# A change to a kernel

A Trainium2 kernel in Tile for eight cores. Each change is traced through the code before it is run; then its result is given, and at the end why.

## The inputs

From the reference program:

~~~python
D_MODEL = 1024
BATCH = 1
SEQ = 1024
DEPTH = 1
D_LRU = 1024
LRU_HEADS = 16
LRU_BW = D_LRU // LRU_HEADS
RG_C = 8.0
CONV_K = 4
D_SSD = 1024
SSD_HEAD_DIM = 64
SSD_HEADS = D_SSD // SSD_HEAD_DIM
SSD_GROUPS = 4
SSD_STATE = 128
SSD_CHUNK = 128
SSD_CONV_DIM = D_SSD + 2 * SSD_GROUPS * SSD_STATE
D_MIX = D_LRU + D_SSD
IN_COLS = 2 * D_LRU + D_SSD + SSD_CONV_DIM + SSD_HEADS
MOE_GROUPS = 4
EXPERTS_PER_GROUP = 8
N_EXPERTS = MOE_GROUPS * EXPERTS_PER_GROUP
TOP_K = 2
D_EXPERT = 512
MOE_BLOCK = 128
EPS = 1e-6
kernel_name = "hybrid_rglru_ssd_hmoe_trunk"
~~~

## The kernel

This version passes the check below. Parts that the changes do not touch are left out, as marked.

~~~python
from concourse import mybir
import concourse.bass as bass
import concourse.tile as tile
from concourse.libnrt import PhysicalAddress, get_dma_mask_from_physical, logical_to_physical_core_id
A = mybir.ActivationFunctionType
OP = mybir.AluOpType
AX = mybir.AxisListType
BF = mybir.dt.bfloat16
FH = mybir.dt.float16
F32 = mybir.dt.float32
FR = mybir.dt.float32r
I32 = mybir.dt.int32
U32 = mybir.dt.uint32
ET = mybir.EngineType
WS = 256.0
GROUPS = [list(range(8))]
E8 = ("core_a", "core_b", "hbm")
P = 128
T = 1024
EPS = 1e-6
# ... lines 21 to 36 left out
def kernel(tc, ins, outs, dbg=None):
    nc = tc.nc
    V, S, PE, PO, SY = nc.vector, nc.scalar, nc.tensor, nc.gpsimd, nc.sync
    ins = {k: v[:] for k, v in ins.items()}
    out = outs[0][:]
# ... lines 42 to 50 stand in the diff
            t_ = psp.tile([P, n], dt, name=name, tag="sm", bufs=2)
            return t_
        part = nc.dram_tensor("part", [T, T], BF)
        h2all = nc.dram_tensor("h2all", [T, T], BF)
        def exch(dst, src, pattern, repeat=False):
            with tc.collective(replica_groups=GROUPS, shared_outs=[dst], sems=1) as cc:
                (recv,) = cc.sems
                kw = {"repeat" if repeat else "rearrange": pattern}
                inc = cc.remote_dma_broadcast_einops(dst, src, remote_sem=recv, **kw)
# ... lines 60 to 65 stand in the diff
                root = arm.logical - me
                phys = [logical_to_physical_core_id(root + r, arm.node_id_4, trn_type="TRN2") for r in range(8)]
                pa = PhysicalAddress.from_phys(phys[0], node_id=arm.node_id_4)
                masks = [get_dma_mask_from_physical(p_, phys[0]) for p_ in phys]
                cc.remote_dma(dst[:, me], src, remote_sem=recv, pid=pa.pnc, routing_id=pa.rid,
                              dma_engine_mask=masks[me])
                if me == 0:
                    cc.wait_inc(recv, sum(m.bit_count() for m in masks), acquire=[dst])
        def exch2(pairs, pattern):
            with tc.collective(replica_groups=GROUPS, shared_outs=[d_ for d_, _ in pairs], sems=len(pairs)) as cc:
                incs = [cc.remote_dma_broadcast_einops(d_, s_, remote_sem=cc.sems[j], rearrange=pattern)
                        for j, (d_, s_) in enumerate(pairs)]
                for j, (d_, s_) in enumerate(pairs):
                    cc.wait_inc(cc.sems[j], incs[j], acquire=[d_])
                trig = cc.last_trigger
            return trig
        def after(inst, trig):
            tc.add_manual_dep(inst.ins, trig.ins.name,
                              mybir.DependencyInfo(mybir.DependencyClass.Sync, mybir.DependencyReason.DATA))
        id32 = keep.tile([P, P], F32, name="id32")
        idb = keep.tile([P, P], BF, name="idb")
        idh = keep.tile([P, P], FH, name="idh")
        ones32 = keep.tile([P, P], F32, name="ones32")
# ... lines 89 to 93 left out
        neg_half = keep.tile([P, 8], F32, name="neg_half")
        V.memset(neg_half[:], -0.5)
        wg = keep.tile([P, 4, 8, 512], BF, name="wg")
        wu = keep.tile([P, 4, 8, 512], BF, name="wu")
        wout = keep.tile([P, 16, T], BF, name="wout")
# ... lines 99 to 102 left out
        rcl = keep.tile([P, 8, 130], F32, name="rcl")
# ... lines 104 to 106 left out
        xT = sx.tile([P, 8, T], BF, name="xT")
        s1cm = tc.sbuf_pool(name="s1", bufs=1)
        s1 = s1cm.__enter__()
        def big(name, dt=F32, w=T):
            t_ = s1.tile([P, w], dt, name=name, tag=name)
            return t_
        PO.memset(idb[:], 0.0)
        PO.affine_select(out=idb[:], in_=idb[:], compare_op=OP.not_equal, fill=1.0, base=0,
                         pattern=[[-1, P]], channel_multiplier=1)
        PO.memset(id32[:], 0.0)
        PO.affine_select(out=id32[:], in_=id32[:], compare_op=OP.not_equal, fill=1.0, base=0,
                         pattern=[[-1, P]], channel_multiplier=1)
        V.memset(ones32[:], 1.0)
        x2d = ins["x"][0]
        xns = []
        for tg in ("rr", "ii", "aa", "tt"):
# ... lines 123 to 153 stand in the diff
            SY.dma_start(out=vec[4:5, :], in_=ins["lru_conv_b"])
            SY.dma_start(out=vec[5:6, :], in_=ins["lru_ba"].rearrange("a h b -> a (h b)"))
            SY.dma_start(out=vec[6:7, :], in_=ins["lru_bx"].rearrange("a h b -> a (h b)"))
            SY.dma_start(out=vec[7:8, :], in_=ins["lru_lambda"])
            SY.dma_start(out=vec[8:9, :], in_=ins["lru_norm"])
# ... lines 159 to 181 stand in the diff
            SY.dma_start(out=wrb[:, :, 0:4], in_=ins["w_coarse"][0].rearrange("(p k) c -> p k c", k=8))
# ... lines 183 to 217 stand in the diff
            ptv = pt[:].rearrange("p (k t) -> p k t", k=8)
# ... lines 219 to 254 stand in the diff
        lsr = s1.tile([P, P], FR, name="lsr")
        PO.affine_select(out=upf[:], in_=ones32[:], compare_op=OP.is_ge, fill=0.0, base=0,
                         pattern=[[1, P]], channel_multiplier=-1)
        V.tensor_sub(lsr[:], ones32[:], upf[:])
        V.tensor_sub(upb[:], upf[:], id32[:])
        PO.iota(iotb[:], pattern=[[1, 256]], base=0, channel_multiplier=0, allow_small_or_imprecise_dtypes=True)
        PO.iota(iot[:], pattern=[[1, 8]], base=0, channel_multiplier=0, allow_small_or_imprecise_dtypes=True)
        PO.iota(info[:, :, :, 0], pattern=[[0, 8], [0, 4]], base=0, channel_multiplier=1,
                allow_small_or_imprecise_dtypes=True)
        PO.iota(info[:, :, :, 1], pattern=[[128, 8], [0, 4]], base=-int(BIG), channel_multiplier=0,
# ... lines 265 to 447 stand in the diff
            cs = slice(h * 512, (h + 1) * 512)
            hi = pay[:, 4 * h:4 * h + 4, 0:64].bitcast(BF)
            lo = pay[:, 4 * h:4 * h + 4, 64:128].bitcast(BF)
            yv = y[:, cs].rearrange("p (s t) -> p s t", s=4)
            S.activation(hi, yv, A.Copy, scale=vcol(ncol))
            S.activation(ysq[:, cs], y[:, cs], A.Square)
            V.scalar_tensor_tensor(lo, yv, vcol(ncol), hi, OP.mult, OP.subtract)
        def payload_b(pay, ysq):
            pq = ps1("pq")
            for s_ in range(8):
                PE.matmul(pq[:, 2 * s_:2 * s_ + 1], lhsT=ysq[:, s_ * P:(s_ + 1) * P], rhs=onesb[:, 0:1],
                          start=True, stop=True)
            q2 = pay[:, :, 128:130]
# ... lines 461 to 489 stand in the diff
        sdcm = tc.sbuf_pool(name="sd", bufs=1, side="right")
        sd = sdcm.__enter__()
        wdn = []
        def load_down(pool, g):
            wd_ = pool.tile([P, 4, T], BF, name=f"wdn{g}")
# ... lines 495 to 518 stand in the diff
            o = pw[:, hf * 512:(hf + 1) * 512]
            for r in range(8):
# ... lines 521 to 527 stand in the diff
        wmm(pwl, rcl, 0, 1)
        s1cm.__exit__(None, None, None)
        s3cm = tc.sbuf_pool(name="s3", bufs=1)
        s3 = s3cm.__enter__()
# ... lines 532 to 549 stand in the diff
        rs = s3.tile([P, 4], F32, name="rs")
        def mean_sq(j, rc):
            V.tensor_reduce(rs[:, j:j + 1], rc[:, :, 128:130].rearrange("p r f -> p f r"), axis=AX.XY, op=OP.add)
            V.tensor_scalar(rs[:, j:j + 1], rs[:, j:j + 1], 1.0 / T, EPS, OP.mult, OP.add)
            PO.tensor_tensor(rs[:, j:j + 1], rs[:, j:j + 1], neg_half[:, 0:1], OP.pow)
        mean_sq(0, rcl)
        x2 = s3.tile([P, T], F32, name="x2")
# ... lines 557 to 559 left out
        rs2 = s3.tile([P, 4], F32, name="rs2")
        jk = s3.tile([P, T], BF, name="jk", tag="hid0")
        for h in range(2):
            cs = slice(h * 512, (h + 1) * 512)
            V.scalar_tensor_tensor(x2[:, cs], pws[:, cs], rs[:, 1:2], x2[:, cs], OP.mult, OP.add)
            S.activation(jk[:, cs], x2[:, cs], A.Square, scale=1.0 / 32, accum_out=rs2[:, 2 + h:3 + h])
        def rsq_of(src2, dst, rows=slice(0, P)):
            V.tensor_scalar(dst, src2[:, 0:1], src2[:, 1:2], EPS, OP.add, OP.add)
# ... lines 568 to 573 stand in the diff
        x2T = s3.tile([P, 8, P], F32, name="x2T", tag="XT", bufs=2)
        x2v = x2[:].rearrange("p (d k) -> p d k", k=8)
        for q in range(2):
            pt = ps1("ptr")
# ... lines 578 to 621 left out
        V.tensor_add(o1[:], o1[:], o2[:])
        G = s3.tile([P, 8, 4], F32, name="G")
        V.tensor_tensor(G[:, :, 0:4], o1[:].unsqueeze(2).broadcast_to([P, 8, 4]),
# ... lines 625 to 630 stand in the diff
        V.tensor_scalar(pm[:], Mk[:], -BIG, BIG, OP.mult, OP.add)
        V.tensor_copy(info[:, :, :, 2], Wt[:, :, 0:4])
        V.tensor_sub(info[:, :, :, 3], Wt[:, :, 0:4], info[:, :, :, 2])
        ppos = ps1("ppos")
        pposv = ppos[:, 0:32].rearrange("p (r g) -> p r g", r=8)
        PE.matmul(pposv, lhsT=upb[:], rhs=Mk[:], start=True, stop=False)
# ... lines 637 to 679 left out
        def xpose(X, XT, b):
            Xv = X.rearrange("p (d k) -> p d k", k=8)
            pt = ps1("ptX", BF)
            ptv = pt[:].rearrange("p (k t) -> p k t", k=8)
# ... lines 684 to 740 left out
        msch = tc.manual_schedule(engines={ET.PE})
# ... lines 742 to 767 left out
        with tc.manual_schedule(engines={ET.PE}):
# ... lines 769 to 771 left out
        with tc.manual_schedule(engines={ET.PE}):
# ... lines 773 to 794 left out
        of = s3.tile([P, T], BF, name="of", tag="h2")
        jk = s3.tile([P, T], BF, name="jk2", tag="hid0")
# ... lines 797 to 800 left out
        rank = SY.partition_id()
        outv = out[0].rearrange("(r p) f -> p r f", p=P)
        xfs = []
        for h in range(2):
            xf = s3.tile([P, T], F32, name="xf", tag="XT", bufs=2)
# ... lines 806 to 818 stand in the diff
            rsq_of(rs2[rows, 2:4], rs2[rows, 1:2], rows)
        def scale_of(h):
            rows = half_rows(h)
            S.activation(of[rows, 0:512], xfs[h][rows, 0:512], A.Copy, scale=rs2[rows, 1:2])
            V.tensor_scalar(of[rows, 512:], xfs[h][rows, 512:], rs2[rows, 1:2], None, OP.mult)
        def send_of(h):
            rows = half_rows(h)
            to_rank0(fin, fin.sems[h], oall[rows], of[rows])
            with tc.If(rank == 0):
                SY.dma_start(out=outv[rows], in_=oall[rows])
        with tc.collective(replica_groups=GROUPS, shared_outs=[oall], sems=2) as fin:
            with tc.manual_schedule(engines={ET.PE, ET.DVE, ET.Activation}):
# ... lines 831 to 838 stand in the diff
                norm_of(1)
                scale_of(1)
            send_of(1)
        s3cm.__exit__(None, None, None)
        sdcm.__exit__(None, None, None)
# ... lines 844 to 847 left out
~~~

## The check

Each version is built for the chip and then run in the instruction-level simulator with its race detector on. The run must end, and the outputs must be finite and agree with the reference within bounds. A version can fail by a data race, a semaphore race, a deadlock, NaN or inf, wrong values, a read of memory that it has not written, or a refusal by the build. The simulator fills memory that was never written with NaN and refuses most reads of bytes that still belong to an earlier tile. Tile gives a tile its slot at its first write; tiles of one tag take their slots in the order in which the code first writes them, while other ready work may be reordered; a deadlock over slots is found when the kernel is built.

## Change 1, to the kernel above

~~~diff
--- before.py
+++ after.py
@@ -42,9 +42,13 @@
     pid = nc.partition_id()
     pk = tc.sbuf_pool(name="keep", bufs=1)
     with pk as keep, tc.psum_pool(name="ps", bufs=1) as psp:
-        def ps2(name, dt=F32):
+        turn = [0]
+        def ps2(name, dt=F32, m=None):
+            if m is None:
+                m = turn[0] % 3
+                turn[0] += 1
             n = 4096 // mybir.dt.size(dt)
-            t_ = psp.tile([P, n], dt, name=name, tag="mm", bufs=3)
+            t_ = psp.tile([P, n], dt, name=name, tag=f"m{m}", bufs=1)
             return t_
         def ps1(name, dt=F32):
             n = 2048 // mybir.dt.size(dt)
@@ -60,6 +64,20 @@
                 trig = cc.last_trigger
                 cc.wait_inc(recv, inc, acquire=[dst])
             return trig
+        def pair_swap(dst, src):
+            with tc.collective(replica_groups=GROUPS, shared_outs=[dst], sems=1, alternate_barrier_sems=True) as cc:
+                (recv,) = cc.sems
+                for arm in tc.SwitchCoreId([ET.Pool], n=128):
+                    me = arm.logical % 8
+                    two = [arm.logical ^ 1, arm.logical]
+                    phys = [logical_to_physical_core_id(r, arm.node_id_4, trn_type="TRN2") for r in two]
+                    tot = 0
+                    for p_ in phys:
+                        pa = PhysicalAddress.from_phys(p_, node_id=arm.node_id_4)
+                        cc.remote_dma(dst[:, me % 2], src, remote_sem=recv, pid=pa.pnc, routing_id=pa.rid,
+                                      dma_engine_mask=get_dma_mask_from_physical(int(arm) % 128, p_))
+                        tot += get_dma_mask_from_physical(p_, int(arm) % 128).bit_count()
+                    cc.wait_inc(recv, tot, acquire=[dst])
         def to_rank0(cc, recv, dst, src):
             for arm in tc.SwitchCoreId([ET.Pool], n=128):
                 me = arm.logical % 8
@@ -123,31 +141,43 @@
             xn_ = s1.tile([P, 2, T], BF, name="xn_" + tg, tag=tg)
             xns.append(xn_)
         w_in = ins["w_in"][0].rearrange("(p k) n -> p k n", k=8)
-        wraw = []
-        for b in range(6):
-            wr_ = s1.tile([P, 8, P], BF, name=f"wraw{b}", tag=f"w{b % 4}")
-            wraw.append(wr_)
+        c0 = pid * 128
+        half = pid // 2
+        g0 = half * 128 + (pid % 2) * 512
+        LX, XS, BC, GA, ZZ = range(5)
+        offs = {LX: c0, GA: c0 + 1024, ZZ: c0 + 2048, XS: c0 + 3072, BC: g0 + 4096}
+        wraw = {}
+        for b, tg in ((LX, "w0"), (BC, "w1"), (XS, "w2"), (GA, "w3"), (ZZ, "w4")):
+            wr_ = s1.tile([P, 8, P], BF, name=f"wraw{b}", tag=tg)
+            wraw[b] = wr_
         wdt = s1.tile([P, 8, 2], BF, name="wdt")
         nm = s1.tile([P, 8], BF, name="nm")
-        c0 = pid * 128
-        g0 = (pid // 2) * 128
-        LX, XS, BB, CC, GA, ZZ = range(6)
-        offs = {LX: c0, GA: c0 + 1024, ZZ: c0 + 2048, XS: c0 + 3072, BB: g0 + 4096, CC: g0 + 4608}
-        zero = s1.tile([P, P], BF, name="zero")
-        V.memset(zero[:], 0.0)
+        zero = s1.tile([P, T], BF, name="zero", tag="Lm")
         vec = s1.tile([32, P], BF, name="vec")
-        V.memset(vec[:], 0.0)
+        gwb = s1.tile([P, 2, P], BF, name="gwb")
+        dtb = s1.tile([P, 2], BF, name="dtb")
+        alb = s1.tile([P, 2], BF, name="alb")
+        wov = ins["w_out"][0].rearrange("(b p) n -> p b n", p=P)
         def load_w(b):
             SY.dma_start(out=wraw[b][:], in_=w_in[:, :, bass.ds(offs[b], P)])
+        def load_wout(q):
+            return SY.dma_start(out=wout[:, 4 * q:4 * q + 4, :], in_=wov[:, 4 * q:4 * q + 4, :])
+        def load_e(w, nme, g):
+            return SY.dma_start(out=w[:, g], in_=ins[nme][0][bass.ds(pid + 8 * g, 1)].rearrange(
+                "a (p k) n -> p (a k) n", k=8))
+        msch = tc.manual_schedule(engines={ET.PE, ET.DVE, ET.Activation})
+        msch.__enter__()
+        V.memset(vec[:], 0.0)
+        V.memset(gwb[:], 0.0)
+        V.memset(zero[:], 0.0)
         with nc.allow_non_contiguous_dma(reason="small strided loads"):
             SY.dma_start(out=nm[:], in_=ins["norm_mix"][0].rearrange("(p k) -> p k", k=8))
+            load_w(LX)
             for c in range(8):
-                if c == 4:
-                    load_w(LX)
                 SY.dma_start(out=xns[c // 2][:, c % 2, :], in_=x2d[c * P:(c + 1) * P, :])
             SY.dma_start(out=wdt[:], in_=w_in[:, :, bass.ds(pid * 2 + 5120, 2)])
-            for b in (XS, BB, CC):
-                load_w(b)
+            load_w(BC)
+            load_w(XS)
             scw = ins["ssd_conv_w"][0]
             scb = ins["ssd_conv_b"]
             SY.dma_start(out=vec[0:4, :], in_=ins["lru_conv_w"][0])
@@ -159,23 +189,17 @@
             SY.dma_start(out=vec[9:10, :], in_=ins["ssd_norm"])
             SY.dma_start(out=vec[10:14, :], in_=scw[:, bass.ds(c0, P)])
             SY.dma_start(out=vec[14:18, :], in_=scw[:, bass.ds(g0 + 1024, P)])
-            SY.dma_start(out=vec[18:22, :], in_=scw[:, bass.ds(g0 + 1536, P)])
             SY.dma_start(out=vec[22:23, :], in_=scb[:, bass.ds(c0, P)])
             SY.dma_start(out=vec[23:24, :], in_=scb[:, bass.ds(g0 + 1024, P)])
-            SY.dma_start(out=vec[24:25, :], in_=scb[:, bass.ds(g0 + 1536, P)])
             SY.dma_start(out=vec[25:26, :].rearrange("a (h p) -> a h p", h=2),
                          in_=ins["ssd_d"].unsqueeze(2).broadcast_to([1, 2, 64]))
-            dtb = s1.tile([P, 2], BF, name="dtb")
-            alb = s1.tile([P, 2], BF, name="alb")
             SY.dma_start(out=dtb[:], in_=ins["ssd_dt_bias"].broadcast_to([P, 2]))
             SY.dma_start(out=alb[:], in_=ins["ssd_a_log"].broadcast_to([P, 2]))
-            gwb = s1.tile([P, 2, P], BF, name="gwb", tag="Bh")
-            V.memset(gwb[:], 0.0)
+            load_w(GA)
+            load_w(ZZ)
             for j, nme in enumerate(("lru_wa", "lru_wx")):
                 for h in range(2):
                     SY.dma_start(out=gwb[64 * h:64 * h + 64, j, 64 * h:64 * h + 64], in_=ins[nme][0, h])
-            load_w(GA)
-            load_w(ZZ)
             SY.dma_start(out=nf[:], in_=ins["norm_ffn"][0].rearrange("(p k) -> p k", k=8))
             SY.dma_start(out=rbias[:, 0:4], in_=ins["b_coarse"].broadcast_to([P, 4]))
             SY.dma_start(out=rbias[:, 4:36], in_=ins["b_fine"].rearrange("a g e -> a (g e)").broadcast_to([P, 32]))
@@ -183,35 +207,24 @@
             for g in range(4):
                 SY.dma_start(out=wrb[:, :, 4 + 8 * g:12 + 8 * g],
                              in_=ins["w_fine"][0, g].rearrange("(p k) e -> p k e", k=8))
-            for hf in range(2):
-                SY.dma_start(out=wout[:, 8 * hf:8 * hf + 8, :],
-                             in_=ins["w_out"][0, 1024 * hf:1024 * hf + 1024].rearrange("(b p) n -> p b n", p=P))
-            for w, nme in ((wg, "w_gate"), (wu, "w_up")):
-                for g in range(4):
-                    SY.dma_start(out=w[:, g],
-                                 in_=ins[nme][0][bass.ds(pid + 8 * g, 1)].rearrange("a (p k) n -> p (a k) n", k=8))
             for r in range(8):
-                SY.dma_start(out=part[r * P:(r + 1) * P, :].rearrange("p (a f) -> p a f", f=P),
-                             in_=zero[:].unsqueeze(1).broadcast_to([P, 8, P]))
-        msch = tc.manual_schedule(engines={ET.PE})
-        msch.__enter__()
+                SY.dma_start(out=part[r * P:(r + 1) * P, :], in_=zero[:])
         nmf = s1.tile([P, 8], F32, name="nmf")
         V.tensor_scalar(nmf[:], nm[:], WS, None, OP.mult)
-        whi, wlo = {}, {}
+        whi, wlo, wts = {}, {}, {}
         def nm_b(n):
             return nmf[:].unsqueeze(2).broadcast_to([P, 8, n])
-        def prep_w(b, lo_eng=None):
+        def prep_w(b):
+            wt = s1.tile([P, 8, P], F32, name="wt", tag="cp")
+            wts[b] = wt
+            V.tensor_tensor(wt[:], wraw[b][:], nm_b(P), OP.mult)
             wh_ = s1.tile([P, 8, P], FH, name="wh_", tag="wh", bufs=5)
             whi[b] = wh_
-            if b in (BB, CC):
-                V.tensor_tensor(wh_[:], wraw[b][:], nm_b(P), OP.mult)
-                return
-            wt = s1.tile([P, 8, P], F32, name="wt", tag="xs")
-            V.tensor_tensor(wt[:], wraw[b][:], nm_b(P), OP.mult)
+            S.copy(wh_[:], wt[:])
+        def prep_lo(b, eng):
             wl_ = s1.tile([P, 8, P], BF, name="wl_", tag="wl", bufs=2)
             wlo[b] = wl_
-            S.copy(wh_[:], wt[:])
-            (lo_eng or PO).tensor_tensor(wl_[:], wt[:], wh_[:], OP.subtract)
+            eng.tensor_tensor(wl_[:], wts[b][:], whi[b][:], OP.subtract)
         ssq = s1.tile([P, 8], F32, name="ssq")
         def xpose_in(c):
             pt = ps1("ptx", BF)
@@ -219,36 +232,44 @@
             xv = xns[c // 2][:, c % 2, :].rearrange("p (d k) -> p d k", k=8)
             for k in range(8):
                 PE.transpose(ptv[:, k, :], xv[:, :, k], idb[:])
-            dst = xT[:, :, c * P:(c + 1) * P]
-            V.tensor_copy(dst, ptv)
-            junk = s1.tile([P, T], BF, name="junk", tag="Ch")
+            V.tensor_copy(xT[:, :, c * P:(c + 1) * P], ptv)
+        def sumsq(c):
+            junk = s1.tile([P, T], BF, name="junk", tag="bp")
             S.activation(junk[:], xns[c // 2][:, c % 2, :], A.Square, accum_out=ssq[:, c:c + 1])
-        def proj_half(b, pp, hf):
-            o = pp[:, hf * 512:(hf + 1) * 512]
+        def proj_half(b, o, hf):
             sl_ = slice(hf * 512, (hf + 1) * 512)
             both = b in wlo
             for k in range(8):
-                PE.matmul(o, lhsT=whi[b][:, k, :], rhs=xT[:, k, sl_], start=(k == 0), stop=(k == 7 and not both))
+                m_ = PE.matmul(o, lhsT=whi[b][:, k, :], rhs=xT[:, k, sl_], start=(k == 0), stop=(k == 7 and not both))
             if both:
                 for k in range(8):
-                    PE.matmul(o, lhsT=wlo[b][:, k, :], rhs=xT[:, k, sl_], start=False, stop=(k == 7))
-        st = {}
-        def proj(b, dst, between=None, after_=None):
-            pp = ps2("pp")
-            proj_half(b, pp, 0)
-            if between:
-                between()
-            proj_half(b, pp, 1)
-            if after_:
-                after_()
-            V.tensor_tensor(dst, pp[:], st["rb"][:], OP.mult)
-        for c in range(8):
-            xpose_in(c)
-            if c == 3:
-                prep_w(LX, V)
-        V.tensor_copy(idh[:], idb[:])
+                    m_ = PE.matmul(o, lhsT=wlo[b][:, k, :], rhs=xT[:, k, sl_], start=False, stop=(k == 7))
+            return m_
+        def half_tile(name, m):
+            t_ = ps2(name, m=m)
+            return t_[:, 0:512]
+        prep_w(LX)
+        xpose_in(0)
+        xpose_in(1)
+        prep_lo(LX, V)
+        sumsq(0)
+        sumsq(1)
+        xpose_in(2)
+        xpose_in(3)
+        sumsq(2)
+        sumsq(3)
         V.memset(onesb[:], 1.0)
         V.memset(epsc[:], 1e-30)
+        plx = ps2("plx", m=0)
+        proj_half(LX, plx[:, 0:512], 0)
+        for c in range(4, 8):
+            xpose_in(c)
+            sumsq(c)
+        rstd = s1.tile([P, 8], F32, name="rstd")
+        V.tensor_scalar(rstd[:], ssq[:], WS * WS / T, WS * WS * EPS, OP.mult, OP.add)
+        PO.tensor_tensor(rstd[:], rstd[:], neg_half[:], OP.pow)
+        proj_half(LX, plx[:, 512:], 1)
+        V.tensor_copy(idh[:], idb[:])
         onesr = s1.tile([P, P], FR, name="onesr")
         V.tensor_copy(onesr[:], ones32[:])
         upf = s1.tile([P, P], F32, name="upf")
@@ -265,183 +286,233 @@
                 allow_small_or_imprecise_dtypes=True)
         z3 = s1.tile([P, 3], F32, name="z3")
         V.memset(z3[:], 0.0)
-        lx = big("lx", F32, T + 4)
-        V.memset(lx[:, 0:3], 0.0)
-        def prelude():
-            rstd = s1.tile([P, 8], F32, name="rstd")
-            V.tensor_scalar(rstd[:], ssq[:], WS * WS / T, WS * WS * EPS, OP.mult, OP.add)
-            PO.tensor_tensor(rstd[:], rstd[:], neg_half[:], OP.pow)
-            dg = s1.tile([P, 8, P], F32, name="dg", tag="u")
-            V.tensor_tensor(dg[:], id32[:].unsqueeze(1).broadcast_to([P, 8, P]),
-                            rstd[:].unsqueeze(2).broadcast_to([P, 8, P]), OP.mult)
-            rb = s1.tile([P, T], F32, name="rb")
-            pb = ps2("pb")
-            for h in range(2):
-                PE.matmul(pb[:, h * 512:(h + 1) * 512], lhsT=ones32[:],
-                          rhs=dg[:].rearrange("p c t -> p (c t)")[:, h * 512:(h + 1) * 512], start=True, stop=True)
-            S.copy(rb[:], pb[:])
-            st.update(rb=rb, rstd=rstd)
-        proj(LX, lx[:, 3:3 + T], None, prelude)
-        rstd = st["rstd"]
+        wbc = s1.tile([P, 8, P], FH, name="wh_", tag="wh", bufs=5)
+        whi[BC] = wbc
+        V.tensor_tensor(wbc[:], wraw[BC][:], nm_b(P), OP.mult)
         prep_w(XS)
+        prep_lo(XS, PO)
+        dg = s1.tile([P, 8, P], F32, name="dg", tag="u")
+        V.tensor_tensor(dg[:], id32[:].unsqueeze(1).broadcast_to([P, 8, P]),
+                        rstd[:].unsqueeze(2).broadcast_to([P, 8, P]), OP.mult)
+        rb = s1.tile([P, T], F32, name="rb")
+        pb = ps2("pb", m=1)
+        for h in range(2):
+            PE.matmul(pb[:, h * 512:(h + 1) * 512], lhsT=ones32[:],
+                      rhs=dg[:].rearrange("p c t -> p (c t)")[:, h * 512:(h + 1) * 512], start=True, stop=True)
+        wd32 = s1.tile([P, 8, 2], F32, name="wd32")
+        wd = s1.tile([P, 8, 4], BF, name="wd")
+        V.tensor_tensor(wd32[:], wdt[:], nm_b(2), OP.mult)
+        V.tensor_copy(wd[:, :, 0:2], wd32[:])
+        V.tensor_sub(wd[:, :, 2:4], wd32[:], wd[:, :, 0:2])
         pv = ps1("pv", BF)
         PE.transpose(pv[:, 0:32], vec[:], idb[0:32, 0:32])
         vc = s1.tile([P, 32], F32, name="vc")
         V.tensor_copy(vc[:], pv[:, 0:32])
         def vcol(i):
             return vc[:, i:i + 1]
-        def conv_dve(src, w0, bias, tmp, dst):
-            V.tensor_scalar(tmp[:], src[:, 3:3 + T], vcol(w0 + 3), bias, OP.mult, OP.add)
-            V.scalar_tensor_tensor(tmp[:], src[:, 2:2 + T], vcol(w0 + 2), tmp[:], OP.mult, OP.add)
-            V.scalar_tensor_tensor(tmp[:], src[:, 1:1 + T], vcol(w0 + 1), tmp[:], OP.mult, OP.add)
-            V.scalar_tensor_tensor(dst[:], src[:, 0:T], vcol(w0), tmp[:], OP.mult, OP.add)
-        wd32 = s1.tile([P, 8, 2], F32, name="wd32")
-        wd = s1.tile([P, 8, 4], BF, name="wd")
-        V.tensor_tensor(wd32[:], wdt[:], nm_b(2), OP.mult)
-        V.tensor_copy(wd[:, :, 0:2], wd32[:])
-        V.tensor_sub(wd[:, :, 2:4], wd32[:], wd[:, :, 0:2])
+        lam = s1.tile([P, 4], F32, name="lam")
+        V.scalar_tensor_tensor(lam[:, 0:1], vcol(7), -1.0, vcol(7), OP.mult, OP.min)
+        hb = s1.tile([P, 2], F32, name="hb")
+        V.tensor_scalar(hb[:], vc[:, 5:7], 0.5, None, OP.mult)
+        Ab = s1.tile([P, 2], F32, name="Ab")
+        S.activation(Ab[:], alb[:], A.Exp)
+        S.activation(lam[:, 0:1], lam[:, 0:1], A.Exp)
+        S.copy(rb[:, 0:512], pb[:, 0:512])
+        S.copy(rb[:, 512:], pb[:, 512:])
         pdt = ps1("pdt")
         pdtv = pdt[:, 0:32].rearrange("p (c h) -> p c h", c=8)
         for c in range(8):
             for k in range(8):
                 PE.matmul(pdtv[:, c, :], lhsT=xT[:, k, c * P:(c + 1) * P], rhs=wd[:, k, :],
                           start=(k == 0), stop=(k == 7))
+        dgw = s1.tile([P, 4, P], FR, name="dgw", tag="xsp")
+        V.tensor_tensor(dgw[:], id32[:].unsqueeze(1).broadcast_to([P, 4, P]),
+                        vc[:, 14:18].unsqueeze(2).broadcast_to([P, 4, P]), OP.mult)
+        gwr = s1.tile([P, 2, P], FR, name="gwr")
+        V.tensor_copy(gwr[:], gwb[:])
+        pbc = ps2("pbc", m=2)
+        for hf in range(2):
+            proj_half(BC, pbc[:, hf * 512:(hf + 1) * 512], hf)
+        lx = big("lx", F32, T + 4)
+        V.memset(lx[:, 0:3], 0.0)
+        V.tensor_tensor(lx[:, 3:3 + T], plx[:], rb[:], OP.mult)
+        dtt = s1.tile([P, 8, 4], F32, name="dtt")
         dt = s1.tile([P, 8, 2], F32, name="dt")
-        dtt = s1.tile([P, 8, 4], F32, name="dtt")
         dt2 = s1.tile([P, 8, 2], F32, name="dt2")
         V.tensor_tensor(dtt[:], pdtv, rstd[:].unsqueeze(2).broadcast_to([P, 8, 4]), OP.mult)
         V.tensor_add(dt[:], dtt[:, :, 0:2], dtt[:, :, 2:4])
         V.tensor_tensor(dt[:], dt[:], dtb[:].unsqueeze(1).broadcast_to([P, 8, 2]), OP.add)
         V.scalar_tensor_tensor(dt2[:], dt[:], -1.0, dt[:], OP.mult, OP.min)
         S.activation(dt2[:], dt2[:], A.Exp)
+        u = big("u", FR)
+        ctmp = big("cp", F32, T + 4)[:, 0:T]
+        V.tensor_scalar(ctmp, lx[:, 3:3 + T], vcol(3), vcol(4), OP.mult, OP.add)
+        V.tensor_scalar(lam[:, 0:1], lam[:, 0:1], 1.0, None, OP.add)
         V.tensor_scalar(dt2[:], dt2[:], 1.0, None, OP.add)
-        lam = s1.tile([P, 4], F32, name="lam")
-        V.scalar_tensor_tensor(lam[:, 0:1], vcol(7), -1.0, vcol(7), OP.mult, OP.min)
-        S.activation(lam[:, 0:1], lam[:, 0:1], A.Exp)
-        V.tensor_scalar(lam[:, 0:1], lam[:, 0:1], 1.0, None, OP.add)
-        Ab = s1.tile([P, 2], F32, name="Ab")
-        S.activation(Ab[:], alb[:], A.Exp)
         S.activation(dt2[:], dt2[:], A.Ln)
         S.activation(lam[:, 0:1], lam[:, 0:1], A.Ln)
+        V.scalar_tensor_tensor(ctmp, lx[:, 2:2 + T], vcol(2), ctmp, OP.mult, OP.add)
+        dA = s1.tile([P, 8, 2], F32, name="dA")
         V.scalar_tensor_tensor(dt[:], dt[:], 0.0, dt2[:], OP.max, OP.add)
+        V.scalar_tensor_tensor(dA[:], dt[:], -1.0, Ab[:].unsqueeze(1).broadcast_to([P, 8, 2]), OP.mult, OP.mult)
         V.scalar_tensor_tensor(lam[:, 1:2], vcol(7), 0.0, lam[:, 0:1], OP.min, OP.subtract)
         V.tensor_scalar(lam[:, 2:3], lam[:, 1:2], 4.0, None, OP.mult)
-        hb = s1.tile([P, 2], F32, name="hb")
-        V.tensor_scalar(hb[:], vc[:, 5:7], 0.5, None, OP.mult)
-        dA = s1.tile([P, 8, 2], F32, name="dA")
-        V.scalar_tensor_tensor(dA[:], dt[:], -1.0, Ab[:].unsqueeze(1).broadcast_to([P, 8, 2]), OP.mult, OP.mult)
-        u = big("u", FR)
-        ctmp = big("cp", F32, T + 4)[:, 0:T]
-        conv_dve(lx, 0, vcol(4), ctmp, u)
-        xsp = big("xsp", F32, T + 4)
+        k4 = lam[:, 2:3]
+        Rm = []
+        for q, tg in enumerate(("aa", "aa", "tt", "tt")):
+            if q % 2 == 0:
+                Rq2 = s1.tile([P, 8, P], FR, name="Rq", tag=tg)
+            PO.tensor_tensor(Rq2[:, 4 * (q % 2):4 * (q % 2) + 4, :], upf[:].unsqueeze(1).broadcast_to([P, 4, P]),
+                             dA[:].rearrange("p c h -> p (c h)")[:, 4 * q:4 * q + 4].unsqueeze(2).broadcast_to([P, 4, P]),
+                             OP.mult)
+            Rm.append(Rq2[:, 4 * (q % 2):4 * (q % 2) + 4, :])
+        V.scalar_tensor_tensor(ctmp, lx[:, 1:1 + T], vcol(1), ctmp, OP.mult, OP.add)
+        bp = big("bp", FR, T + 4)
+        V.tensor_copy(bp[:, 0:3], z3[:])
+        V.tensor_tensor(bp[:, 3:3 + T], pbc[:], rb[:], OP.mult)
+        V.scalar_tensor_tensor(u[:], lx[:, 0:T], vcol(0), ctmp, OP.mult, OP.add)
+        prep_w(GA)
+        prep_lo(GA, PO)
+        xsp = big("lx", F32, T + 4)
         V.memset(xsp[:, 0:3], 0.0)
-        proj(XS, xsp[:, 3:3 + T])
-        for b in (BB, CC, GA, ZZ):
-            prep_w(b)
-        gwr = s1.tile([P, 2, P], FR, name="gwr")
-        V.tensor_copy(gwr[:], gwb[:])
         xs = big("xs")
-        pr = ps2("pr")
-        pi = ps2("pi")
-        for j, pp in enumerate((pr, pi)):
-            for hf in range(2):
-                PE.matmul(pp[:, hf * 512:(hf + 1) * 512], lhsT=gwr[:, j, :], rhs=u[:, hf * 512:(hf + 1) * 512],
-                          start=True, stop=True)
+        xh = s1.tile([P, T], FH, name="xh", tag="wh", bufs=5)
+        pxs0 = half_tile("pxs0", 0)
+        proj_half(XS, pxs0, 0)
+        pc = ps2("pc", m=1)
+        for hf in range(2):
+            for k in range(4):
+                PE.matmul(pc[:, hf * 512:(hf + 1) * 512], lhsT=dgw[:, k, :],
+                          rhs=bp[:, hf * 512 + k:hf * 512 + k + 512], start=(k == 0), stop=(k == 3))
+        bcm = s1.tile([P, T], FH, name="bcm", tag="w1")
+        S.activation(bcm[:], pc[:], A.Silu, bias=vcol(23))
+        msch.__exit__(None, None, None)
+        BCt = s1.tile([P, 2, T], FH, name="BCt")
+        pair_swap(BCt[:], bcm[:])
+        Bh, Ch = BCt[:, 0], BCt[:, 1]
+        msch = tc.manual_schedule(engines={ET.PE, ET.DVE, ET.Activation})
+        msch.__enter__()
+        def conv_xs(hf):
+            sl_ = slice(hf * 512, (hf + 1) * 512)
+            px = (pxs0, pxs1)[hf] if hf else pxs0
+            V.tensor_tensor(xsp[:, 3 + hf * 512:515 + hf * 512], px, rb[:, sl_], OP.mult)
+            V.tensor_scalar(xs[:, sl_], xsp[:, 3 + hf * 512:515 + hf * 512], vcol(13), vcol(22), OP.mult, OP.add)
+            for k in (2, 1, 0):
+                V.scalar_tensor_tensor(xs[:, sl_], xsp[:, k + hf * 512:k + 512 + hf * 512], vcol(10 + k), xs[:, sl_],
+                                       OP.mult, OP.add)
+        def silu_xs(hf):
+            sl_ = slice(hf * 512, (hf + 1) * 512)
+            S.activation(xs[:, sl_], xs[:, sl_], A.Silu)
+            V.tensor_copy(xh[:, sl_], xs[:, sl_])
         rr = big("rr")
         ii = big("ii")
-        S.activation(rr[:], pr[:], A.Tanh, bias=hb[:, 0:1], scale=0.5)
-        S.activation(ii[:], pi[:], A.Tanh, bias=hb[:, 1:2], scale=0.5)
-        k4 = lam[:, 2:3]
+        def gates(hf):
+            sl_ = slice(hf * 512, (hf + 1) * 512)
+            for j, dst in enumerate((rr, ii)):
+                pg_ = ps1("pgate")
+                PE.matmul(pg_[:, 0:512], lhsT=gwr[:, j, :], rhs=u[:, sl_], start=True, stop=True)
+                S.activation(dst[:, sl_], pg_[:, 0:512], A.Tanh, bias=hb[:, j:j + 1], scale=0.5)
+        Lm = s1.tile([P, 16, P], FH, name="Lm", tag="Lm")
+        ea = s1.tile([P, 16, P], FH, name="ea", tag="cp")
+        cd = s1.tile([P, 16], F32, name="cd")
+        def seg_mm(lhs, q, m):
+            pse = ps2("pse", m=m)
+            for hf in range(2):
+                PE.matmul(pse[:, hf * 512:(hf + 1) * 512], lhsT=lhs[:],
+                          rhs=Rm[2 * q + hf].rearrange("p a l -> p (a l)"), start=True, stop=True)
+            return pse
+        def seg_exp(dst, q, pse):
+            S.activation(dst[:].rearrange("p a l -> p (a l)")[:, q * 1024:(q + 1) * 1024], pse[:], A.Exp)
+            if dst is ea:
+                S.activation(cd[:, q * 8:(q + 1) * 8], pse[:].rearrange("p (a l) -> p a l", l=P)[:, :, 127], A.Exp)
+        gates(0)
+        conv_xs(0)
+        pse1 = seg_mm(lsr, 0, 2)
+        pxs1 = half_tile("pxs1", 0)
+        proj_half(XS, pxs1, 1)
+        silu_xs(0)
+        V.scalar_tensor_tensor(ii[:, 0:512], ii[:, 0:512], 1.0, u[:, 0:512], OP.add, OP.mult)
+        prep_w(ZZ)
+        prep_lo(ZZ, PO)
+        seg_exp(Lm, 0, pse1)
+        gates(1)
+        pse2 = seg_mm(lsr, 1, 1)
+        seg_exp(Lm, 1, pse2)
+        pse3 = seg_mm(onesr, 0, 2)
+        seg_exp(ea, 0, pse3)
+        conv_xs(1)
+        gp = big("bp", F32, T + 4)
+        zp = big("xsp", F32, T + 4)
+        def proj_out(b, dst, hf, m):
+            sl_ = slice(hf * 512, (hf + 1) * 512)
+            pp = half_tile("pp", m)
+            m_ = proj_half(b, pp, hf)
+            return pp, dst[:, 3 + hf * 512:515 + hf * 512], rb[:, sl_], m_
+        def evac(t_):
+            V.tensor_tensor(t_[1], t_[0], t_[2], OP.mult)
+        tg0 = proj_out(GA, gp, 0, 0)
+        for q in range(4):
+            after(load_wout(q), tg0[3])
+        for g in range(2):
+            after(load_e(wg, "w_gate", g), tg0[3])
+        Lv = Lm[:].rearrange("p (c h) l -> p c h l", h=2)
+        pse4 = seg_mm(onesr, 1, 1)
+        psc = ps2("psc", m=2)
+        pscv = psc[:].rearrange("p (c l) -> p c l", c=8)
+        for c in range(8):
+            PE.matmul(pscv[:, c, :], lhsT=Bh[:, c * P:(c + 1) * P], rhs=Ch[:, c * P:(c + 1) * P], start=True, stop=True)
+        ptb = ps1("ptb", FH)
+        ptbv = ptb[:].rearrange("p (c n) -> p c n", c=8)
+        for c in range(8):
+            PE.transpose(ptbv[:, c, :], Bh[:, c * P:(c + 1) * P], idh[:])
         aa = big("aa")
+        S.activation(aa[:], rr[:], A.Exp, bias=k4, scale=k4)
+        seg_exp(ea, 1, pse4)
         tt = big("tt")
-        S.activation(aa[:], rr[:], A.Exp, bias=k4, scale=k4)
         S.activation(tt[:], rr[:], A.Tanh, bias=k4, scale=k4)
-        a2 = big("rr")
+        a2 = rr
         S.activation(a2[:], aa[:], A.Square)
-        bp = big("bp", FR, T + 4)
-        V.tensor_copy(bp[:, 0:3], z3[:])
-        proj(BB, bp[:, 3:3 + T])
-        conv_dve(xsp, 10, vcol(22), ctmp, xs)
-        dgw = s1.tile([P, 8, P], FR, name="dgw", tag="xsp")
-        V.tensor_tensor(dgw[:], id32[:].unsqueeze(1).broadcast_to([P, 8, P]),
-                        vc[:, 14:22].unsqueeze(2).broadcast_to([P, 8, P]), OP.mult)
-        Rm = []
-        for q, tg in enumerate(("Bh", "Ch", "w2", "w3")):
-            Rq = s1.tile([P, 4, P], FR, name="Rq", tag=tg)
-            PO.tensor_tensor(Rq[:], upf[:].unsqueeze(1).broadcast_to([P, 4, P]),
-                             dA[:].rearrange("p c h -> p (c h)")[:, 4 * q:4 * q + 4].unsqueeze(2).broadcast_to([P, 4, P]),
-                             OP.mult)
-            Rm.append(Rq)
+        V.scalar_tensor_tensor(ii[:, 512:], ii[:, 512:], 1.0, u[:, 512:], OP.add, OP.mult)
+        xdt = s1.tile([P, 8, 2, 64], FH, name="xdt", tag="w2")
+        xdd = s1.tile([P, 8, 2, 64], FH, name="xdd", tag="w0")
+        def xdt_half(hf):
+            ptx = ps1("ptxs", FH)
+            ptxv = ptx[:, 0:512].rearrange("p (c n) -> p c n", c=4)
+            for c in range(4):
+                PE.transpose(ptxv[:, c, :], xh[:, (4 * hf + c) * P:(4 * hf + c + 1) * P], idh[:])
+            cs = slice(4 * hf, 4 * hf + 4)
+            V.tensor_tensor(xdt[:, cs], ptx[:, 0:512].rearrange("p (c h q) -> p c h q", c=4, h=2),
+                            dt[:, cs].unsqueeze(3).broadcast_to([P, 4, 2, 64]), OP.mult)
+            V.tensor_tensor(xdd[:, cs], xdt[:, cs], Lv[:, cs, :, 127:128].broadcast_to([P, 4, 2, 64]), OP.mult)
+        scm = s1.tile([P, 8, P], FH, name="scm", tag="wh", bufs=5)
+        V.tensor_tensor(scm[:], pscv, upf[:].unsqueeze(1).broadcast_to([P, 8, P]), OP.mult)
+        evac(tg0)
         V.scalar_tensor_tensor(tt[:], a2[:], 1.0, tt[:], OP.add, OP.mult)
-        V.scalar_tensor_tensor(ii[:], ii[:], 1.0, u[:], OP.add, OP.mult)
-        cp = big("cp", FR, T + 4)
-        V.tensor_copy(cp[:, 0:3], z3[:])
-        proj(CC, cp[:, 3:3 + T])
-        mm = big("rr")
+        tg1 = proj_out(GA, gp, 1, 0)
+        Bt = s1.tile([P, 8, P], FH, name="Bt", tag="wh", bufs=5)
+        S.copy(Bt[:], ptbv)
+        xdt_half(0)
+        mm = rr
         S.activation(mm[:], tt[:], A.Sqrt, scale=-0.25, bias=epsc[:, 0:1])
+        Ml = s1.tile([P, 8, 2, P], FH, name="Ml", tag="lx")
+        V.tensor_tensor(Ml[:], Lv, scm[:].unsqueeze(2).broadcast_to([P, 8, 2, P]), OP.mult)
+        CE = s1.tile([P, 8, 2, P], FH, name="CE", tag="u")
+        PO.tensor_tensor(CE[:], ea[:].rearrange("p (c h) l -> p c h l", h=2),
+                         Ch.rearrange("p (c l) -> p c l", c=8).unsqueeze(2).broadcast_to([P, 8, 2, P]), OP.mult)
+        evac(tg1)
+        silu_xs(1)
         V.tensor_tensor(ii[:], ii[:], mm[:], OP.mult)
-        hh = big("tt")
+        hh = tt
         V.tensor_tensor_scan(hh[:], aa[:], ii[:], 0.0, OP.mult, OP.add)
-        Lm = s1.tile([P, 16, P], FH, name="Lm")
-        ea = s1.tile([P, 16, P], FH, name="ea", tag="u")
-        cd = s1.tile([P, 16], F32, name="cd")
-        for dst, lhs in ((Lm, lsr), (ea, onesr)):
-            for q in range(2):
-                pse = ps2("pse")
-                for hf in range(2):
-                    PE.matmul(pse[:, hf * 512:(hf + 1) * 512], lhsT=lhs[:],
-                              rhs=Rm[2 * q + hf][:].rearrange("p a l -> p (a l)"), start=True, stop=True)
-                S.activation(dst[:].rearrange("p a l -> p (a l)")[:, q * 1024:(q + 1) * 1024], pse[:], A.Exp)
-                if dst is ea:
-                    S.activation(cd[:, q * 8:(q + 1) * 8], pse[:].rearrange("p (a l) -> p a l", l=P)[:, :, 127], A.Exp)
-        Bh = big("Bh", FH)
-        Ch = big("Ch", FH)
-        for j, (src, dst) in enumerate(((bp, Bh), (cp, Ch))):
-            pc = ps2("pc")
-            for hf in range(2):
-                for k in range(4):
-                    PE.matmul(pc[:, hf * 512:(hf + 1) * 512], lhsT=dgw[:, 4 * j + k, :],
-                              rhs=src[:, hf * 512 + k:hf * 512 + k + 512], start=(k == 0), stop=(k == 3))
-            S.activation(dst[:], pc[:], A.Silu, bias=vcol(23 + j))
-        xsv = xs
-        S.activation(xsv[:], xs[:], A.Silu)
-        xh = s1.tile([P, T], FH, name="xh", tag="wh", bufs=5)
-        V.tensor_copy(xh[:], xsv[:])
-        gp = big("lx", F32, T + 4)
-        Lv = Lm[:].rearrange("p (c h) l -> p c h l", h=2)
-        so = {}
-        def ssd_a():
-            ptb = ps1("ptb", FH)
-            ptbv = ptb[:].rearrange("p (c n) -> p c n", c=8)
-            for c in range(8):
-                PE.transpose(ptbv[:, c, :], Bh[:, c * P:(c + 1) * P], idh[:])
-            Bt = s1.tile([P, 8, P], FH, name="Bt", tag="wh", bufs=5)
-            S.copy(Bt[:], ptbv)
-            psc = ps2("psc")
-            pscv = psc[:].rearrange("p (c l) -> p c l", c=8)
-            for c in range(8):
-                PE.matmul(pscv[:, c, :], lhsT=Bh[:, c * P:(c + 1) * P], rhs=Ch[:, c * P:(c + 1) * P],
-                          start=True, stop=True)
-            ptx = ps1("ptxs", FH)
-            ptxv = ptx[:].rearrange("p (c n) -> p c n", c=8)
-            for c in range(8):
-                PE.transpose(ptxv[:, c, :], xh[:, c * P:(c + 1) * P], idh[:])
-            xdt = s1.tile([P, 8, 2, 64], FH, name="xdt", tag="w2")
-            xdd = s1.tile([P, 8, 2, 64], FH, name="xdd", tag="w3")
-            V.tensor_tensor(xdt[:], ptx[:].rearrange("p (c h q) -> p c h q", c=8, h=2),
-                            dt[:].unsqueeze(3).broadcast_to([P, 8, 2, 64]), OP.mult)
-            V.tensor_tensor(xdd[:], xdt[:], Lv[:, :, :, 127:128].broadcast_to([P, 8, 2, 64]), OP.mult)
-            scm = s1.tile([P, 8, P], FH, name="scm", tag="wh", bufs=5)
-            V.tensor_tensor(scm[:], pscv, upf[:].unsqueeze(1).broadcast_to([P, 8, P]), OP.mult)
-            Ml = s1.tile([P, 8, 2, P], FH, name="Ml", tag="rr")
-            V.tensor_tensor(Ml[:], Lv, scm[:].unsqueeze(2).broadcast_to([P, 8, 2, P]), OP.mult)
-            CE = s1.tile([P, 8, 2, P], FH, name="CE", tag="xsp")
-            PO.tensor_tensor(CE[:], ea[:].rearrange("p (c h) l -> p c h l", h=2),
-                             Ch[:].rearrange("p (c l) -> p c l", c=8).unsqueeze(2).broadcast_to([P, 8, 2, P]), OP.mult)
-            so.update(Bt=Bt, xdt=xdt, xdd=xdd, Ml=Ml, CE=CE)
-        proj(GA, gp[:, 3:3 + T], ssd_a)
-        gg = big("aa")
+        gg = rr
         S.activation(gg[:], gp[:, 3:3 + T], A.Gelu_apprx_tanh)
+        tz0 = proj_out(ZZ, zp, 0, 1)
+        xdt_half(1)
+        pst = ps2("pst", m=2)
+        pstv = pst[:].rearrange("p (c n) -> p c n", c=8)
+        for c in range(7):
+            PE.matmul(pstv[:, c, :], lhsT=Bt[:, c, :], rhs=xdd[:, c].rearrange("p h q -> p (h q)"),
+                      start=True, stop=True)
         yl = big("ii")
         V.tensor_tensor(yl[:], gg[:], hh[:], OP.mult)
         def payload_a(pay, ysq, y, ncol, h):
@@ -461,29 +532,26 @@
             V.tensor_copy(q2[:, :, 0:1], pq[:, 0:16].rearrange("p (s o) -> p s o", o=2)[:, :, 0:1])
         payl = s1.tile([P, 8, 130], F32, name="payl", tag="bp")
         V.memset(payl[:, :, 128:130], 0.0)
-        ysql = s1.tile([P, T], BF, name="ysql", tag="w0")
+        ysql = s1.tile([P, T], BF, name="ysql", tag="w1")
         for h in range(2):
             payload_a(payl, ysql, yl, 8, h)
-        def ssd_b():
-            pst = ps2("pst")
-            pstv = pst[:].rearrange("p (c n) -> p c n", c=8)
-            for c in range(7):
-                PE.matmul(pstv[:, c, :], lhsT=so["Bt"][:, c, :], rhs=so["xdd"][:, c].rearrange("p h q -> p (h q)"),
-                          start=True, stop=True)
-            Sf = s1.tile([P, 8, P], F32, name="Sf", tag="aa")
-            Sh = s1.tile([P, 8, P], FH, name="Sh", tag="wh", bufs=5)
-            V.tensor_copy(Sf[:, 1, :], pstv[:, 0, :])
-            for c in range(1, 7):
-                for h in range(2):
-                    V.scalar_tensor_tensor(Sf[:, c + 1, 64 * h:64 * h + 64], Sf[:, c, 64 * h:64 * h + 64],
-                                           cd[:, 2 * c + h:2 * c + h + 1], pstv[:, c, 64 * h:64 * h + 64],
-                                           OP.mult, OP.add)
-            S.copy(Sh[:, 1:8, :], Sf[:, 1:8, :])
-            payload_b(payl, ysql)
-            so["trl"] = exch(rcl[:], payl[:], "R P S F -> S P R F")
-            so["Sh"] = Sh
-        zp = big("cp", F32, T + 4)
-        proj(ZZ, zp[:, 3:3 + T], ssd_b)
+        evac(tz0)
+        Sf = s1.tile([P, 8, P], F32, name="Sf", tag="aa")
+        Sh = s1.tile([P, 8, P], FH, name="Sh", tag="wh", bufs=5)
+        V.tensor_copy(Sf[:, 1, :], pstv[:, 0, :])
+        for c in range(1, 7):
+            for h in range(2):
+                V.scalar_tensor_tensor(Sf[:, c + 1, 64 * h:64 * h + 64], Sf[:, c, 64 * h:64 * h + 64],
+                                       cd[:, 2 * c + h:2 * c + h + 1], pstv[:, c, 64 * h:64 * h + 64],
+                                       OP.mult, OP.add)
+        tz1 = proj_out(ZZ, zp, 1, 0)
+        payload_b(payl, ysql)
+        trig_l = exch(rcl[:], payl[:], "R P S F -> S P R F")
+        for g in range(2, 4):
+            after(load_e(wg, "w_gate", g), trig_l)
+        after(load_e(wu, "w_up", 0), trig_l)
+        S.copy(Sh[:, 1:8, :], Sf[:, 1:8, :])
+        evac(tz1)
         zs = zp[:, 3:3 + T]
         S.activation(zs, zs, A.Silu)
         sxcm.__exit__(None, None, None)
@@ -495,24 +563,21 @@
             wdn.append(wd_)
             return SY.dma_start(out=wd_[:], in_=ins["w_down"][0][bass.ds(pid + 8 * g, 1)].rearrange(
                 "a (b p) n -> p (a b) n", p=P))
-        load_down(sd, 0)
-        load_down(sd, 1)
-        py = ps2("py")
+        py = ps2("py", m=1)
         pyv = py[:].rearrange("p (c l) -> p c l", c=8)
         for c in range(8):
             for h in range(2):
                 o = pyv[64 * h:64 * h + 64, c, :]
-                PE.matmul(o, lhsT=so["xdt"][:, c, h, :], rhs=so["Ml"][:, c, h, :], start=True, stop=(c == 0))
+                PE.matmul(o, lhsT=xdt[:, c, h, :], rhs=Ml[:, c, h, :], start=True, stop=(c == 0))
                 if c > 0:
-                    PE.matmul(o, lhsT=so["Sh"][:, c, 64 * h:64 * h + 64], rhs=so["CE"][:, c, h, :],
-                              start=False, stop=True)
+                    PE.matmul(o, lhsT=Sh[:, c, 64 * h:64 * h + 64], rhs=CE[:, c, h, :], start=False, stop=True)
         ys = big("tt")
         pays = s1.tile([P, 8, 130], F32, name="pays", tag="lx")
         V.memset(pays[:, :, 128:130], 0.0)
-        ysqs = s1.tile([P, T], BF, name="ysqs", tag="w1")
+        ysqs = s1.tile([P, T], BF, name="ysqs", tag="w3")
         for h in range(2):
             cs = slice(h * 512, (h + 1) * 512)
-            V.scalar_tensor_tensor(ys[:, cs], xsv[:, cs], vcol(25), py[:, cs], OP.mult, OP.add)
+            V.scalar_tensor_tensor(ys[:, cs], xs[:, cs], vcol(25), py[:, cs], OP.mult, OP.add)
             V.tensor_tensor(ys[:, cs], ys[:, cs], zs[:, cs], OP.mult)
             payload_a(pays, ysqs, ys, 9, h)
         def wmm(pw, rc, base, hf):
@@ -521,7 +586,7 @@
                 wv = wout[:, base + r, hf * 512:(hf + 1) * 512]
                 PE.matmul(o, lhsT=rc[:, r, 0:64].bitcast(BF), rhs=wv, start=(r == 0), stop=False)
                 PE.matmul(o, lhsT=rc[:, r, 64:128].bitcast(BF), rhs=wv, start=False, stop=(r == 7))
-        pwl = ps2("pwl")
+        pwl = ps2("pwl", m=2)
         wmm(pwl, rcl, 0, 0)
         payload_b(pays, ysqs)
         trig_s = exch(rcs[:], pays[:], "R P S F -> S P R F")
@@ -532,18 +597,18 @@
         xo = s3.tile([P, T], BF, name="xo")
         nfb = s3.tile([P, T], BF, name="nfb")
         fnb = s3.tile([P, T], BF, name="fnb")
-        SY.dma_start(out=xo[:], in_=x2d[bass.ds(c0, P), :])
-        SY.dma_start(out=nfb[:], in_=ins["norm_ffn"].broadcast_to([P, T]))
-        after(load_down(s3, 2), trig_s)
-        after(load_down(s3, 3), trig_s)
-        SY.dma_start(out=fnb[:], in_=ins["final_norm"].unsqueeze(0).broadcast_to([P, T]))
+        after(SY.dma_start(out=xo[:], in_=x2d[bass.ds(c0, P), :]), trig_s)
+        after(SY.dma_start(out=nfb[:], in_=ins["norm_ffn"].broadcast_to([P, T])), trig_s)
+        for g in range(1, 4):
+            after(load_e(wu, "w_up", g), trig_s)
+        after(load_down(sd, 0), trig_s)
         sgs, sus = [], []
         for j in range(2):
             sgu = s3.tile([P, 2, 4, 256], F32, name="sgu", tag=f"sgsu{j}")
             PO.memset(sgu[:], 0.0)
             sgs.append(sgu[:, 0])
             sus.append(sgu[:, 1])
-        pws = ps2("pws")
+        pws = ps2("pws", m=0)
         wmm(pws, rcs, 8, 0)
         wmm(pws, rcs, 8, 1)
         msch.__exit__(None, None, None)
@@ -568,6 +633,7 @@
             PO.tensor_tensor(dst, dst, neg_half[rows, 0:1], OP.pow)
         rsq_of(rs2[:, 2:4], rs2[:, 0:1])
         V.scalar_tensor_tensor(h2[:], x2[:], rs2[:, 0:1], nfb[:], OP.mult, OP.mult)
+        after(load_down(sd, 1), trig_s)
         trig_h = exch(h2all[:], h2[:], "R P F -> S (R P) F", True)
         wr = s3.tile([P, 8, 36], F32, name="wr")
         V.tensor_tensor(wr[:], wrb[:], nf[:].unsqueeze(2).broadcast_to([P, 8, 36]), OP.mult)
@@ -625,6 +691,9 @@
                         oh[:].unsqueeze(1).broadcast_to([P, 8, 4]), OP.mult)
         Wt = s3.tile([P, 8, 4], F32, name="Wt")
         trig_g = exch(Wt[:], G[:], "R P S F -> S P R F")
+        after(SY.dma_start(out=fnb[:], in_=ins["final_norm"].unsqueeze(0).broadcast_to([P, T])), trig_g)
+        after(load_down(s3, 2), trig_g)
+        after(load_down(s3, 3), trig_g)
         Mk = s3.tile([P, 8, 4], BF, name="Mk")
         V.tensor_scalar(Mk[:], Wt[:, :, 0:4], 0.0, None, OP.is_gt)
         pm = s3.tile([P, 8, 4], F32, name="pm")
@@ -806,13 +875,17 @@
             xfs.append(xf)
         def half_rows(h):
             return slice(64 * h, 64 * h + 64)
-        def add_up(h, j):
+        def sq_of(h, j):
+            rows, cs = half_rows(h), slice(j * 512, (j + 1) * 512)
+            S.activation(jk[rows, cs], x2[rows, cs], A.Square, scale=1.0 / 32, accum_out=rs2[rows, 2 + j:3 + j])
+        def add_up(h, j, sq=True):
             rows, cs = half_rows(h), slice(j * 512, (j + 1) * 512)
             for c in range(4):
                 PE.matmul(pfs[h][j][rows, 0:512], lhsT=sel[:, 48 - 16 * c:112 - 16 * c], rhs=wout[:, 8 + 4 * h + c, cs],
                           start=(c == 0), stop=(c == 3))
             V.tensor_tensor(x2[rows, cs], x2[rows, cs], pfs[h][j][rows, 0:512], OP.add)
-            S.activation(jk[rows, cs], x2[rows, cs], A.Square, scale=1.0 / 32, accum_out=rs2[rows, 2 + j:3 + j])
+            if sq:
+                sq_of(h, j)
         def norm_of(h):
             rows = half_rows(h)
             V.tensor_tensor(xfs[h][rows], x2[rows], fnb[rows], OP.mult)
@@ -831,8 +904,9 @@
                 add_up(0, 0)
                 add_up(0, 1)
                 norm_of(0)
-                add_up(1, 0)
+                add_up(1, 0, False)
                 scale_of(0)
+                sq_of(1, 0)
                 add_up(1, 1)
             send_of(0)
             with tc.manual_schedule(engines={ET.PE, ET.DVE, ET.Activation}):
~~~

### Trace

1. Hunks in order.
 - `ps2` turns one tag "mm" with bufs=3 into tags m0, m1, m2 with bufs=1.
 - `pair_swap` is new: collective, one recv semaphore, Pool switch.
 - `wraw` becomes five blocks; BB and CC merge into BC. `zero` grows and takes tag Lm. Manual order now covers PE, DVE and Activation from the start.
 - Loads of `wout`, `wg`, `wu` move later behind `after`.
 - `prep_w` splits off `prep_lo`; `proj` becomes `half_tile`/`proj_out`/`evac`.
 - The middle is reordered: tags cp, lx, xsp, bp, aa, tt, rr, u, w0 to w4, wh, wl.
 - `load_down` and the `fnb` load move; the `xo` and `nfb` loads are put behind `after`. `sq_of` splits from `add_up`.

2. PSUM space. An m tile holds 4096 B, two banks; three make six. "sm" has two one-bank slots. The sum is 8 banks, as before.

3. Which columns does a core project? `g0 = half * 128 + (pid % 2) * 512`. Core 0: w_in columns from 4096, B of group 0. Core 1: 4608, C of group 0. Core 5: 2*128+512+4096 = 4864, C of group 2. Core 7: 4992, C of group 3. Conv rows come from `g0 + 1024`: 1024 for core 0, 1536 for core 1, the old BB and CC offsets. The bias goes to row 23, used as `vcol(23)`; taps 14:18 feed `dgw` with four blocks. Rows 18:22 and 24 stay zero from `V.memset(vec[:], 0.0)` and are no longer used.

4. The swap. `dst[:, me % 2]` gives [P, T], as does `bcm[:]`. Even cores send slot 0, odd cores slot 1, each to `two = [arm.logical ^ 1, arm.logical]`. So both receive B in slot 0 and C in slot 1, matching `Bh, Ch = BCt[:, 0], BCt[:, 1]`. Is the wait count right? The sender uses mask(self, p_), the waiter adds mask(p_, self) for partner and itself. The passing `to_rank0` uses mask(source, destination) the same way round. With `int(arm) % 128` the physical number, the counts agree. `recv` has only these two incrementers, and the wait needs their full sum, so no partial set meets it. `acquire=[dst]` orders the psc and ptb reads.

5. Can a remote write reach BCt before the peer is ready? BCt has its own tag, no earlier tile, and `shared_outs=[dst]` belongs to the collective's entry. A pair that finishes early may enter the next collective, `exch` for `rcl`, before others leave this one's barrier; `alternate_barrier_sems=True` is the line aimed at that. Its implementation is not printed, so this remains a small doubt. The switch stands between an exit and a re-entry of the manual schedule.

6. m0 in order: plx, pxs0, pxs1, tg0, tg1, tz1, pws. pxs0 needs plx read by `V.tensor_tensor(lx[:, 3:3 + T], plx[:], rb[:]...)`, earlier on DVE, which needs `rb` from Activation, which needs pb, issued before pbc on PE. pxs1 needs the first line of conv_xs(0), written before it. tg0 needs conv_xs(1), written before it; tg1 needs evac(tg0); tz1 needs evac(tg1); pws needs evac(tz1). Each reader precedes the next writer.

7. m1: pb, pc, pse2, pse4, tz0, py. pc waits for the rb copies; pse2 for the bcm Silu; pse4 for seg_exp(Lm, 1); tz0 for seg_exp(ea, 1) and its cd read; py for evac(tz0). m2: pbc, pse1, pse3, psc, pst, pwl. pse1 waits for bp; pse3 for seg_exp(Lm, 0); psc for seg_exp(ea, 0); pst for scm; pwl for the Sf scan. All releases are written earlier, so no circle follows from these tags alone.

8. Do the three manual orders cross? First: DVE prep_lo(LX) waits for Activation `S.copy(wh_)`, the first work there. Middle: DVE scm needs psc; PE psc needs seg_exp(ea, 0); that Activation step needs ea's slot cp, held by wt of ZZ until Pool's prep_lo(ZZ). Pool may sit in the swap first, which needs bcm from both partners, and bcm precedes all of this. prep_lo(ZZ) needs a wl slot: LX and XS are the first holders, GA takes LX's, ZZ takes XS's after pxs1, earlier on PE. Last: Activation gg needs evac(tg1) and `ii * mm`; DVE's xh copy needs silu_xs(1), which precedes gg. No loop.

9. `ea` is created before `prep_w(ZZ)` makes its wt under the same tag cp. Does that swap the slot order? The first write of wt comes in prep_w(ZZ); the first write of ea in `seg_exp(ea, 0, pse3)`, later. The slot follows the write, so this holds.

10. wh, five slots: LX, BC, XS, GA, xh fill them. ZZ waits for LX's projection, scm for BC's, Bt for XS's, Sh for GA's. All four projections precede those writes. xh's first half is transposed by xdt_half(0), its second by xdt_half(1) after `silu_xs(1)`.

11. Other tags. lx: lx, xsp, Ml, pays; xsp's last read is conv_xs(1), Ml's is py. bp: junk, bp, gp, payl; payl's memset follows gg. xsp: dgw, then zp. aa: input, Rq, aa, Sf; aa's write waits for pse3, the last reader of `Rm[0:2]`. tt: its write waits for pse4, which precedes it through seg_exp(ea, 1). u: dg, u, CE; CE follows both ii updates. Lm takes the slot after the `part` DMAs read `zero`; those only need an early memset. w1: raw BC, bcm, ysql; ysql follows the send by a long way, with the tile's release left to the framework. The sending side's release rule is not printed.

12. xs windows: hf=0, k=2 reads xsp columns 2 to 513 and k=0 reads 0 to 511; columns 0:3 are zeroed and 3:515 written. hf=1, k=0 reads 512 to 1023, k=2 reads 514 to 1025, written through 1026. `pxs1` is looked up only when hf is 1, after assignment.

13. Aliases on rr: a2 is written after both activations read rr; mm after the DVE step read a2; gg after `ii * mm`. No value is lost.

14. Moved loads. wout: q = 0..3 covers blocks 0 to 15. wg: 0, 1 then 2, 3. wu: 0 then 1 to 3. wdn appends 0, 1, 2, 3. Every block has a load, and `after` only adds waits on earlier instructions. A Sync queue held on tg0 cannot starve the part DMAs, which are ready early.

15. Operands. lx, evac, scm, ys each take one PSUM input. Pool writes Rq, CE and wl from SBUF only. The size change in s1 is about w4 2048 + gwb 512 - zero 256; Bh and Ch (4096) are replaced by BCt (4096). The total cannot be formed, and the growth is small.

16. Tail: sq_of(1, 0) follows scale_of(0) on Activation and precedes sq_of(1, 1); norm_of(1) reads both sums afterwards. Rows 64:128 are disjoint from the first half.

17. Later `ps2` calls rotate strictly with `turn[0] % 3`; most stand in left-out lines, so a long-held tile there cannot be checked.

18. Weighing: nothing printed fails. The riskiest access is psc's read of BCt after the peer's write, closed by `cc.wait_inc(recv, tot, acquire=[dst])`. Remaining doubts are barrier semaphores and the fixed PSUM rotation, a deadlock being the likelier alternative. The forecast is a pass.

Verdict before the run: it passes the check (chance of passing: 76 in 100).

### Result

The version passed the check.

## Why change 1 passed

A near version deadlocked:

~~~text
concourse.bass_interp.DeadlockException: Deadlock detected!
Tile tt_1063 (needed by I-1064, InstActivation from kernel.py::469) is waiting for a slot of tag 'tt' (without tag= or offset=, a tile's tag is its name) of pool 's1' (bufs=1); all of that tag's slots are held by Rq_515.
Tile pse_1092 (needed by I-1093, InstMatmult from kernel.py::421) is waiting for a slot of tag 'm2' of pool 'ps' (bufs=1); all of that tag's slots are held by pse_1040.
If the tiles on a line above must be live at the same time, raise bufs= for their tag or give some of them another tag.
[cut]
~~~

From that version to this one:

~~~diff
--- before.py
+++ after.py
@@ -439,4 +439,6 @@
         pse2 = seg_mm(lsr, 1, 1)
         seg_exp(Lm, 1, pse2)
+        pse3 = seg_mm(onesr, 0, 2)
+        seg_exp(ea, 0, pse3)
         conv_xs(1)
         gp = big("bp", F32, T + 4)
@@ -455,6 +457,6 @@
             after(load_e(wg, "w_gate", g), tg0[3])
         Lv = Lm[:].rearrange("p (c h) l -> p c h l", h=2)
-        pse3 = seg_mm(onesr, 0, 2)
-        psc = ps2("psc", m=1)
+        pse4 = seg_mm(onesr, 1, 1)
+        psc = ps2("psc", m=2)
         pscv = psc[:].rearrange("p (c l) -> p c l", c=8)
         for c in range(8):
@@ -466,4 +468,5 @@
         aa = big("aa")
         S.activation(aa[:], rr[:], A.Exp, bias=k4, scale=k4)
+        seg_exp(ea, 1, pse4)
         tt = big("tt")
         S.activation(tt[:], rr[:], A.Tanh, bias=k4, scale=k4)
@@ -482,5 +485,4 @@
                             dt[:, cs].unsqueeze(3).broadcast_to([P, 4, 2, 64]), OP.mult)
             V.tensor_tensor(xdd[:, cs], xdt[:, cs], Lv[:, cs, :, 127:128].broadcast_to([P, 4, 2, 64]), OP.mult)
-        seg_exp(ea, 0, pse3)
         scm = s1.tile([P, 8, P], FH, name="scm", tag="wh", bufs=5)
         V.tensor_tensor(scm[:], pscv, upf[:].unsqueeze(1).broadcast_to([P, 8, P]), OP.mult)
@@ -488,6 +490,4 @@
         V.scalar_tensor_tensor(tt[:], a2[:], 1.0, tt[:], OP.add, OP.mult)
         tg1 = proj_out(GA, gp, 1, 0)
-        pse4 = seg_mm(onesr, 1, 2)
-        seg_exp(ea, 1, pse4)
         Bt = s1.tile([P, 8, P], FH, name="Bt", tag="wh", bufs=5)
         S.copy(Bt[:], ptbv)
~~~

The easiest place to break is the m2 and tt rotation under the fixed PE, DVE and Activation orders. `pse3 = seg_mm(onesr, 0, 2)` and `seg_exp(ea, 0, pse3)` stand before `conv_xs(1)`, and `seg_exp(ea, 1, pse4)` stands just before `tt`'s first write. So Activation drains `pse3`, then `pse4`, before `S.activation(tt[:], rr[:], A.Tanh, ...)`. By then all four matmuls that read the tt-tagged `Rq` are done, since `Rm[2:4]` feeds the two of `pse2` and the two of `pse4`.

In the near version `pse4 = seg_mm(onesr, 1, 2)` needed the m2 slot held by `pse3`, whose reader `seg_exp(ea, 0, pse3)` came after the tanh into `tt` on Activation. The tanh needed the tt slot, held by `Rq` until `pse4` had read it. That is a circle: the message shows `tt_1063` waiting on `Rq_515`, and `pse_1092` waiting on m2 held by `pse_1040`. These are `pse4` and `pse3`: `pse_1092` is numbered after `tt_1063`, `pse4` is the only `pse` tile written after `tt`, and the m2 tile before it is `pse3`.

The deciding rule: a slot is given at the first write, as the text of the check says, and one-buffer tags release only after the last access to the tile that holds the slot, which a fixed engine order may put too late. By the check's rule such a deadlock is found when the kernel is built.

On a chip. No chip run of this version is shown, and a pass in the simulator leaves that open.

The trace in hindsight. The forecast was right. Step 11 decided it: `tt` is safe because `pse4` precedes it "through seg_exp(ea, 1)"; step 7 supplies the m2 releases. Step 8 looked for crossed orders but did not name the tt and m2 pair. The count in step 15 holds: it says "Bh and Ch (4096) are replaced by BCt (4096)" with growth "w4 2048 + gwb 512 - zero 256". The old tags Bh and Ch did total 4096 bytes and BCt is 2 × 1024 × 2 = 4096, and separately tagged `Lm` was already 4096, so `zero` under Lm does save 256. One remark in step 8 is wrong: it lets Pool sit in the swap until `bcm` is there from both partners. `cc.wait_inc` as written only declares that `recv` will gain a count and holds no engine, so Pool does not wait there for the partner's `bcm`; this core's later accesses to `BCt` do. The step's conclusion, no loop, stands. The pass settles the barrier doubt of step 5 for the simulator only. Step 17 rests on left-out lines.

To carry over. When PSUM or SBUF tags have one buffer and engines keep written order, check for each new tile that the last access to the slot's holder does not need, through another tag, an instruction written after that tile's first write.
